# A change to a kernel

A Trainium2 kernel in Tile. Each change is traced through the code before it is run; then its result is given, and at the end why.

## The inputs

From the reference program:

~~~python
D_MODEL = 1024
BATCH = 1
SEQ = 512
DEPTH = 2
MLA_HEADS = 8
MLA_NOPE = 64
MLA_ROPE = 32
MLA_V = 64
Q_LORA = 384
KV_LORA = 256
MLA_WIDTH = MLA_HEADS * MLA_V
DIL_PAIRS = ((128, 1), (512, 4), (2048, 16))
DIL_GROUPS = 3
DIL_HEADS = 8
DIL_HD = 64
DIL_WIDTH = DIL_HEADS * DIL_HD
ROT_DIM = DIL_HD // 4
MIX_WIDTH = MLA_WIDTH + DIL_WIDTH
ROPE_THETA = 500000.0
Q_BLOCK = 128
EPS = 1e-6
IN_SPLITS = (Q_LORA, KV_LORA, MLA_ROPE, MLA_WIDTH, 3 * DIL_GROUPS * DIL_WIDTH, DIL_WIDTH)
IN_WIDTH = Q_LORA + KV_LORA + MLA_ROPE + MLA_WIDTH + 3 * DIL_GROUPS * DIL_WIDTH + DIL_WIDTH
N_EVEN = (DEPTH + 1) // 2
N_ODD = DEPTH // 2
D_MIX = D_MODEL
A_DK = 128
A_DV = 128
A_WIDTH = D_MIX // 2
A_HEADS = A_WIDTH // A_DK
A_IN = 5 * A_WIDTH
HGRN_CHUNK = 32
B_DH = 64
B_WIDTH = D_MIX - A_WIDTH
B_HEADS = B_WIDTH // B_DH
DECAY_LORA = 64
AAA_LORA = 64
GATE_LORA = 128
B_SPLIT = (B_WIDTH, B_WIDTH, B_WIDTH, DECAY_LORA, DECAY_LORA, AAA_LORA, AAA_LORA, GATE_LORA)
C_GROUPS = 4
def setup_inputs(seed=0):
    out = dict(first_inputs(seed))
    for name, value in second_inputs(seed + 1).items():
        if name != "x":
            out[name + "_2"] = value
    return out
def setup_inputs(seed=0):
    import zlib
    import numpy as np
    out = dict(_drawn_inputs(seed))
    spreads = {}
    factors = {'norm_g': 7.219, 'q_norm_g': 8.0, 'kv_norm_g': 8.0, 'final_g_2': 3.053}
    for name, (base, spread) in spreads.items():
        noise = np.random.default_rng([zlib.crc32(name.encode()), seed]).standard_normal(out[name].shape)
        drawn = base * np.exp(spread * noise) if base else spread * noise
        out[name] = __import__('jax').numpy.asarray(drawn.astype(out[name].dtype))
    for name, factor in factors.items():
        out[name] = (out[name] * factor).astype(out[name].dtype)
    return out
~~~

## The kernel

This version passes the check below. Parts that the changes do not touch are left out, as marked.

~~~python
# ... lines 1 to 5 stand in the diff
from concourse import mybir
dt = mybir.dt
F32, F32R, BF16, I32 = dt.float32, dt.float32r, dt.bfloat16, dt.int32
AF = mybir.ActivationFunctionType
ALU = mybir.AluOpType
AX = mybir.AxisListType
PSUM = bass.MemoryType.PSUM
DRAM = bass.MemoryType.DRAM
S = 512
D = 1024
KD = 8
EPS = 1e-6
NEG = -1e30
class Ctx:
    def __init__(self, tc, es, ins):
        self.tc, self.nc, self.es, self.ins = tc, tc.nc, es, ins
        self.uid = 0
        self.fill = []
        self.ready = []
        self.const = es.enter_context(tc.tile_pool(name="const", bufs=1))
# ... lines 26 to 29 left out
        self.pg = es.enter_context(tc.tile_pool(name="pg", bufs=2, space=PSUM))
        self.px = es.enter_context(tc.tile_pool(name="px", bufs=2, space=PSUM))
        self.py = es.enter_context(tc.tile_pool(name="py", bufs=2, space=PSUM))
# ... lines 33 to 35 left out
        self.ones = self.const.tile([128, 128], F32, name="ones")
        nc.vector.memset(self.ones, 1.0)
    def pool(self, es, name, side, bufs=1):
        self.uid += 1
        return es.enter_context(self.tc.tile_pool(name=f"{name}{self.uid}", bufs=bufs, side=side, reuse_waits="tile"))
# ... lines 41 to 48 left out
    def t2(self, name):
        return self.tmp.tile([128, S], F32, name=name, tag="t2", bufs=6)
# ... lines 51 to 54 left out
    def wslab(self, src, shape, raw=None, eng=None):
        nc = self.nc
        if raw is None:
            raw = self.wraw(src, shape)
        hi = self.w.tile(shape, F32R, name="whi", tag="whi")
        lo = self.w.tile(shape, F32R, name="wlo", tag="wlo")
        nc.scalar.activation(hi, raw, AF.Copy)
        (eng or nc.vector).tensor_tensor(lo, raw, hi.bitcast(F32), op=ALU.subtract)
        return hi, lo
    def side(self, n=1):
        for _ in range(n):
            while self.fill:
                try:
                    next(self.fill[0])
                    break
                except StopIteration:
                    self.fill.pop(0)
    def gemm(self, src, xh, xl, KT=KD, w=None):
# ... lines 73 to 76 left out
        w = w or self.wslab(src, [128, KT, 128])
        self.side()
        ps = self.pg.tile([128, S], F32, name="pg", tag="pg")
        self.products(ps, w, (xh, xl), slice(0, S), KT)
        return ps
    def products(self, ps, w, x, t, KT):
        for k in range(KT):
            self.mm3(ps[:, t], w[0][:, k, :], w[1][:, k, :], at(x[0], k)[:, t], at(x[1], k)[:, t], k == 0, k == KT - 1)
    def early(self, ps, w, x, KT):
        mm = self.nc.tensor.matmul
        for hf, t in enumerate(HALVES):
# ... lines 88 to 90 left out
        for hf, t in enumerate(HALVES):
            for k in range(KT):
                mm(ps[:, t], lhsT=w[0][:, k, :], rhs=x[1][:, k, t], start=False, stop=hf == 1 and k == KT - 1)
    def prepare(self, src, raw=None, eng=None):
        pool, tag = ((self.px, "px"), (self.py, "py"), (self.pg, "pg"))[len(self.ready)]
        self.ready.append((self.wslab(src, [128, KD, 128], raw, eng), pool.tile([128, S], F32, name="pe", tag=tag)))
# ... lines 97 to 99 left out
    def mm3(self, out, ah, al, bh, bl, first, last):
        mm = self.nc.tensor.matmul
        mm(out, lhsT=ah, rhs=bh, start=first, stop=False)
        mm(out, lhsT=ah, rhs=bl, start=False, stop=False)
        mm(out, lhsT=al, rhs=bh, start=False, stop=last)
# ... lines 105 to 118 left out
    def colsum(self, accs, ps, n=4):
        for i in range(n):
            for j, a in enumerate(accs):
                self.nc.tensor.matmul(ps[:, i:i + 1], lhsT=a[:, i * 128:(i + 1) * 128], rhs=self.ones[:, 0:1],
                                      start=j == 0, stop=j == len(accs) - 1)
    def bcast_cols(self, col, ps, n=4):
# ... lines 125 to 127 left out
    def rms_bcast(self, tiles, n, eps=EPS):
        nc = self.nc
        acc = self.t2("sqa")
        for j, t in enumerate(tiles):
            if j == 0:
                nc.scalar.activation(acc, t, AF.Square)
            else:
                sq = self.t2("sq")
                nc.scalar.activation(sq, t, AF.Square)
                nc.vector.tensor_tensor(acc, acc, sq, op=ALU.add)
        ps = self.pz.tile([128, 4], F32, name="pst", tag="pz")
# ... lines 139 to 150 left out
    def out_proj_steps(self, pool, W, k0, mix, xcol, gate=None, done=None, norm=None, parts=None):
# ... lines 152 to 161 left out
        for o in range(KD - late):
# ... lines 163 to 172 left out
        if late:
            last = range(KD - late, KD)
            ws = [self.wslab(W[:, o, k0:k0 + n], [128, n, 128]) for o in last]
            ps = [pp.tile([128, S], F32, name="pl", tag=tag) for pp, tag in ((self.pg, "pg"), (self.pg, "pg"), (self.px, "px"))[:late]]
            for hf, t in enumerate(HALVES):
                for j, o in enumerate(last):
# ... lines 179 to 183 left out
                norm.stats(hf)
            norm.finish()
    def add_x(self, x, ps, gate, o):
        if gate is None:
            self.nc.vector.tensor_tensor(x, x, ps, op=ALU.add)
        else:
            self.nc.vector.scalar_tensor_tensor(x, in0=ps, scalar=gate[:, o:o + 1], in1=x, op0=ALU.mult, op1=ALU.add)
def at(x, k):
    return x[k] if isinstance(x, list) else x[:, k, :]
class Norm:
    late = 2
    def __init__(self, c, hp, x, g, shift, first, g2=None):
        self.c, self.hp, self.x, self.g, self.shift, self.first, self.g2 = c, hp, x, g, shift, first, g2
        self.n = 1 if g2 is None else 2
        self.acc = [None] * self.n
        self.sq = [[], []]
        self.halves = 0
        self.pb = [None, None]
        self.us = {}
    def squares(self, out, k, z, t):
        scale = 1.0 if z == 0 else self.g2[:, k:k + 1]
        self.c.nc.scalar.activation(out, self.x[:, k, t], AF.Square, scale=scale)
    def tile(self, k):
        c = self.c
        for z in range(self.n):
            if k == 0:
                acc = c.tmp.tile([128, S], F32, name="sqa", tag="rb", bufs=2)
                for hf, t in enumerate(HALVES):
                    self.sq[hf].append((z, acc[:, t]))
                self.acc[z] = acc
                self.squares(acc, k, z, slice(0, S))
            else:
                sq = c.t2("sq")
                self.squares(sq, k, z, slice(0, S))
                c.nc.vector.tensor_tensor(self.acc[z], self.acc[z], sq, op=ALU.add)
    def half(self, k, hf):
        for z in range(self.n):
            i = self.halves % 2
            if i == 0:
                self.pair = self.c.t2("sq")
# ... lines 224 to 226 left out
            self.sq[hf].append((z, sq))
    def stats(self, hf):
        c, nc, n = self.c, self.c.nc, self.n
        self.halves = 0
        ps = c.py.tile([128, n, 2], F32, name="pst", tag="py")
        for j, (z, a) in enumerate(self.sq[hf]):
            for i in range(2):
                nc.tensor.matmul(ps[:, z, i:i + 1], lhsT=a[:, 128 * i:128 * i + 128], rhs=c.ones[:, 0:1], start=j == 0 and i == 0,
# ... lines 235 to 248 left out
    def begin(self):
        self.hh = self.hp.tile([128, KD, S], F32R, name="hh", tag="hh", bufs=1)
        self.hl = self.hp.tile([128, KD, S], F32R, name="hl", tag="hl", bufs=1)
        self.high(0, range(KD))
    def finish(self):
# ... lines 254 to 259 left out
        self.high(1, range(4, KD))
        self.low(0, range(4, KD))
        c.prepare(self.first[2], eng=c.nc.gpsimd)
        self.low(1, range(KD))
    def high(self, hf, ks):
        nc, t = self.c.nc, HALVES[hf]
        for k in ks:
            if k % 2 == 0:
                pair = self.c.t2("u")
            self.us[hf, k] = u = pair[:, 256 * (k % 2):256 * (k % 2) + 256]
            nc.vector.scalar_tensor_tensor(u, in0=self.x[:, k, t], scalar=self.g[:, k:k + 1], in1=self.pb[hf], op0=ALU.mult, op1=ALU.mult)
            if self.shift is None:
                self.end = nc.scalar.activation(self.hh[:, k, t], u, AF.Copy).ins
            else:
                nc.scalar.activation(self.hh[:, k, t], u, AF.Identity, bias=self.shift[:, k:k + 1])
    def low(self, hf, ks):
        nc, t = self.c.nc, HALVES[hf]
        for k in ks:
            u, h = self.us.pop((hf, k)), self.hh[:, k, t].bitcast(F32)
            if self.shift is not None:
                nc.scalar.activation(u, u, AF.Identity, bias=self.shift[:, k:k + 1])
            nc.gpsimd.tensor_tensor(self.hl[:, k, t], u, h, op=ALU.subtract)
class Scaled:
# ... lines 283 to 285 left out
    def tile(self, k, square=True):
        c, nc = self.c, self.c.nc
        if k == 0:
            self.hh, self.hl = (self.hp.tile([128, KD, S], F32R, name=t, tag=t, bufs=1) for t in ("hh", "hl"))
            self.acc = c.tmp.tile([128, S], F32, name="sqa", tag="rb", bufs=2)
        x, g, h = self.x[:, k, :], self.g[:, k:k + 1], self.hh[:, k, :]
        self.end = nc.scalar.activation(h, x, AF.Copy, scale=g).ins
        nc.vector.scalar_tensor_tensor(self.hl[:, k, :], in0=x, scalar=g, in1=h.bitcast(F32), op0=ALU.mult, op1=ALU.subtract)
        if square:
            self.square(k)
    def square(self, k):
        c, nc = self.c, self.c.nc
        x = self.x[:, k, :]
        sq = c.t2("sq") if k else self.acc
        nc.scalar.activation(sq, x, AF.Square)
        if k:
            nc.vector.tensor_tensor(self.acc, self.acc, sq, op=ALU.add)
    def finish(self):
        c, nc = self.c, self.c.nc
        ps = c.pz.tile([128, 12], F32, name="pst", tag="pz")
        a = self.acc
        sums = lambda o, t: nc.tensor.matmul(o, lhsT=a[:, t], rhs=c.ones[:, 0:1], start=True, stop=True)
        for i in range(4):
# ... lines 309 to 316 stand in the diff
        nc.vector.tensor_scalar(v, ps, 1.0 / D, EPS, op0=ALU.mult, op1=ALU.add)
        self.rc = c.rsqrt(v, 12, tag="rs12", bufs=1)
# ... lines 319 to 324 stand in the diff
    def put(self, hf):
        c, t = self.c, HALVES[hf]
        for k in range(KD):
            o = c.t2("fin")[:, 0:256]
            c.nc.vector.scalar_tensor_tensor(o, in0=self.x[:, k, t], scalar=self.g[:, k:k + 1], in1=self.pb[hf], op0=ALU.mult, op1=ALU.mult)
            c.nc.sync.dma_start(self.hp[:, k, t], o)
    def begin(self):
# ... lines 332 to 334 left out
def block1_mixers(c, l, nm, mixf, side, w0, fill):
    nc, tc = c.nc, c.tc
    hh, hl, rb, rc = nm.hh, nm.hl, nm.rb, nm.rc
    I = c.ins
    W = I["w_in"][l]
    if True:
        gated = set()
        def gate(*ks, dve=False):
            for k in ks:
                ps = c.gemm(I["w_gate"][l][:, k], hh, hl)
                sg = c.t2("sg")
# ... lines 346 to 362 left out
        with ExitStack() as e2:
            mp = c.pool(e2, "mla", side)
            ropem = mp.tile([128, S], F32, name="ropem")
            nc.sync.dma_start(ropem, I["ropem"])
            nc.vector.tensor_tensor(ropem, ropem, rb, op=ALU.mult)
            ropeq = mp.tile([128, 2, S], F32, name="ropeq")
            nc.sync.dma_start(ropeq, I["ropeq"])
            gq = mp.tile([128, 5], F32, name="gq")
# ... lines 371 to 377 stand in the diff
                    nc.vector.tensor_tensor(cf[:, ct, :], ps, rb, op=ALU.mult)
                else:
                    nc.vector.tensor_tensor(kr[0:64], ps[0:64], ropem[0:64], op=ALU.mult)
                    nc.vector.tensor_tensor(kr1[0:64], ps[64:128], ropem[64:128], op=ALU.mult)
                    nc.vector.tensor_tensor(kr[0:64], kr[0:64], kr1[0:64], op=ALU.add)
                    nc.vector.tensor_copy(kr[64:128], kr[0:64])
            rq = c.rms_bcast([cf[:, k, :] for k in range(3)], 384)
            rk = c.rms_bcast([cf[:, k, :] for k in range(3, 5)], 256)
            krh = mp.tile([128, S], F32R, name="krh")
            krl = mp.tile([128, S], F32R, name="krl")
            c.split(krh, krl, kr)
            ch = mp.tile([128, 5, S], F32R, name="ch")
            cl = mp.tile([128, 5, S], F32R, name="cl")
            for k in (3, 4, 0, 1, 2):
                t = cf[:, k, :]
                nc.vector.scalar_tensor_tensor(t, in0=t, scalar=gq[:, k:k + 1], in1=rq if k < 3 else rk,
# ... lines 394 to 419 stand in the diff
                    qf = c.t2("qf")
                    nc.vector.tensor_tensor(qf, ps, ropeq[:, e, :], op=ALU.mult)
                    qh = mp.tile([128, S], F32R, name="qh", tag="qh", bufs=2)
# ... lines 423 to 428 stand in the diff
                    for i in range(4):
                        sl = slice(i * 128, (i + 1) * 128)
                        sc = c.px.tile([128, S], F32, name="sc", tag="px")
                        c.mm3(sc, qh[:, sl], ql[:, sl], kh[:, e, :], kl[:, e, :], True, True)
                        m = c.sm.tile([128, 3], F32, name="mst", tag="mst", bufs=6)
                        nc.vector.tensor_reduce(m[:, 0:1], sc, axis=AX.X, op=ALU.max)
                        nc.vector.tensor_scalar(m[:, 0:1], m[:, 0:1], -scale, None, op0=ALU.mult)
                        pe = mp.tile([128, S], F32, name="pe", tag="pe", bufs=3)
                        nc.scalar.activation(pe, sc, AF.Exp, bias=m[:, 0:1], scale=scale, accum_out=m[:, 1:2])
# ... lines 438 to 444 left out
                for kt in range(4):
                    for e in range(2):
                        nc.tensor.matmul(po[64 * e:64 * e + 64], lhsT=vm[:, kt, p * 128 + 64 * e:p * 128 + 64 * e + 64],
                                         rhs=pts[e][:, kt, :], start=kt == 0, stop=kt == 3)
                put(p, po)
        with ExitStack() as e2:
            dp = c.pool(e2, "dil", side)
            dd = c.dram
            roped = dp.tile([128, 2, S], F32, name="roped")
            nc.sync.dma_start(roped, I["roped"])
            nc.vector.tensor_tensor(roped, roped, rb.rearrange("p (o t) -> p o t", o=1).to_broadcast([128, 2, S]), op=ALU.mult)
            dmask = dp.tile([128, 5, 256], F32, name="dmask")
            nc.sync.dma_start(dmask, I["dmask"])
# ... lines 458 to 485 stand in the diff
                qk0l = dp.tile([128, 2, S], F32R, name="qk0l", tag="qk0l", bufs=2)
                qk12 = dp.tile([128, 2, 2, S], F32, name="qk12", tag="qk12", bufs=2)
                qk[p] = qk0h, qk0l, qk12
                for gi in range(3):
                    for j in range(2):
                        ps = c.gemm(I["w_dqk"][l][:, 6 * p + 2 * gi + j], hh, hl)
                        sh = c.t2("shf")
                        xr = c.t2("xr")
# ... lines 494 to 496 left out
                        if gi == 0:
                            nc.vector.tensor_tensor(xr, xr, sh, op=ALU.add)
                            c.split(qk0h[:, j, :], qk0l[:, j, :], xr)
                        else:
                            nc.vector.tensor_tensor(qk12[:, j, gi - 1, :].rearrange("p (r j) -> p r j", r=4),
# ... lines 502 to 504 left out
            def attention(p):
                qk0h, qk0l, qk12 = qk.pop(p)
                po = c.pz.tile([128, S], F32, name="po", tag="pz")
                for e in range(2):
# ... lines 509 to 511 left out
                    nm = dp.tile([128, 2, 4], F32, name="nm", tag="nm", bufs=2)
                    pp = dp.tile([128, 4, S], F32, name="pp", tag="pp", bufs=2)
                    for i in range(4):
# ... lines 515 to 517 left out
                        c.mm3(sc[:, 0:256], qk0h[eb, 0, tq], qk0l[eb, 0, tq], qk0h[eb, 1, w0:w0 + 256],
                              qk0l[eb, 1, w0:w0 + 256], True, True)
                        for gi in range(2):
                            nc.tensor.matmul(sc[:, 256 + 128 * gi:384 + 128 * gi], lhsT=qk12[eb, 0, gi, tq],
                                             rhs=qk12[eb, 1, gi, tq], start=True, stop=True)
# ... lines 523 to 526 left out
                        nc.vector.tensor_scalar(nm[:, :, i], st[:, 0, :, i], -0.125, None, op0=ALU.mult)
                        for z in range(2):
                            pz = pp[:, i, 256 * z:256 * z + 256]
                            nc.scalar.activation(pz, pz, AF.Exp, bias=nm[:, z, i:i + 1], scale=0.125,
# ... lines 531 to 545 left out
                    nc.scalar.activation(fa[:, 1:3], fa[:, 1:3], AF.Exp, scale=0.125)
# ... lines 547 to 552 left out
                    for i in range(4):
# ... lines 554 to 559 left out
                        for j, (o, r0, n, vt) in enumerate(blocks):
# ... lines 561 to 570 left out
                        pts.append((pt, blocks))
                    for i in range(4):
                        pt, blocks = pts[i]
                        for j, (o, r0, n, vt) in enumerate(blocks):
                            nc.tensor.matmul(po[eb, 128 * i:128 * i + 128], lhsT=v0[r0:r0 + n, vt, hcol],
                                             rhs=pt[r0:r0 + n, j, :], start=i == 0 and j == 0, stop=False)
                    for i in range(4):
                        pt, _ = pts[i]
                        for j in range(2):
                            nc.tensor.matmul(po[eb, i::4], lhsT=v12[:, j, i, hcol], rhs=pt[:, 2 + j, :],
                                             start=False, stop=i == 3 and j == 1)
                put(4 + p, po)
            steps = chain.from_iterable(operands(p) for p in range(4))
            for p in range(4):
                for _ in range(6 + QL if p == 0 else 6):
                    next(steps, None)
# ... lines 587 to 593 left out
def adaln(c, sc, l, s, place):
    nc, I = c.nc, c.ins
# ... lines 596 to 599 left out
    for j in range(24):
        w = place()
        nc.sync.dma_start(w, I["ada_w"][l, s][:, j])
        nc.vector.tensor_tensor_reduce(w, in0=w, in1=sc, scale=1.0, scalar=0.0, op0=ALU.mult, op1=ALU.add, accum_out=mod[:, j:j + 1])
# ... lines 604 to 607 left out
    nc, I = c.nc, c.ins
# ... lines 609 to 623 left out
def padded(c, pool, ps, bufs=2):
# ... lines 625 to 640 left out
    nc, I = c.nc, c.ins
# ... lines 642 to 661 left out
def rwkv_lora(c, rp, pp, R, hh, hl):
    nc, W = c.nc, c.ins["w_rw"]
    for ct, n in enumerate(("th", "ad", "gd")):
        ps = c.gemm(W[:, ct], hh, hl)
        o = c.t2("rlo") if n == "th" else R["gd"] if n == "gd" else rp.tile([128, S], F32, name=n)
# ... lines 667 to 676 left out
def rwkv_g(c, rp, pp, R, P, hh, hl):
    out = []
    for j, n in enumerate("rkv"):
        ct = 3 + 3 * P + j
        ps = c.gemm(c.ins["w_rw"][:, ct], hh, hl)
        o = rp.tile([128, S], F32, name=n, tag=n, bufs=2)
        rwkv_mix(c, pp, R, ps, ct, o)
        out.append(o)
    R[P] = {"rkv": out}
def rwkv_p(c, rp, R, P):
# ... lines 687 to 699 left out
    sq = c.t2("ksq")
# ... lines 701 to 703 left out
    ss = c.t2("kss")
    nc.vector.tensor_scalar(ss, pb, 1e-12, None, op0=ALU.add)
    y = c.t2("kry")
    nc.scalar.activation(y, ss, AF.Ln)
    nc.scalar.activation(y, y, AF.Exp, scale=-0.5)
# ... lines 709 to 718 left out
    for d in range(2):
        rows = slice(64 * d, 64 * d + 64)
        ps = c.py.tile([128, S], F32, name="pa", tag="py")
        nc.tensor.matmul(ps, lhsT=L["rwkv_a2"][rows], rhs=R["ad"][rows], start=True, stop=True)
        a = ra.tile([128, S], F32, name="ra", tag="ra", bufs=2)
        nc.scalar.activation(a, ps, AF.Sigmoid, bias=R["rwkv_a0"][:, d, P:P + 1])
        as_.append(a)
    AB = ra.tile([128, 2, 8, 64], F32, name="AB", tag="AB", bufs=1)
    for d in range(2):
        ps = c.py.tile([128, S], F32, name="pw", tag="py")
        nc.tensor.matmul(ps, lhsT=w2[:, d, :], rhs=R["th"][d], start=True, stop=True)
# ... lines 730 to 733 left out
def rwkv_a(c, rp, R, P):
# ... lines 735 to 739 left out
    bon = c.t2("bon")
    DD, RT, U = [], [], []
    for d in range(2):
# ... lines 743 to 747 left out
        nc.scalar.activation(eL[:, :, o1:o1 + 64], cum, AF.Exp, scale=-KAP)
        eN = c.t2("eN")
        nc.scalar.activation(ch64(eN), cum, AF.Exp, scale=KAP)
        dd = rp.tile([128, 8], F32, name=f"DD{d}", tag=f"DD{d}", bufs=2)
        nc.gpsimd.tensor_copy(dd, eL[:, :, 0 if bwd else 64])
        DD.append(dd)
# ... lines 754 to 770 left out
        RT.append(rt)
        at = c.t2("at")
# ... lines 773 to 777 left out
        U.append(u)
# ... lines 779 to 803 left out
        for z, src in enumerate((at, BK[:, 0], BK[:, 1])):
# ... lines 805 to 807 left out
            dst = u[z][:, :, 0:64] if z == 0 else u[z][:, :, 64:128]
            nc.scalar.activation(dst, pt.rearrange("p i (e f) -> p (i e) f", e=2), AF.Copy)
# ... lines 810 to 813 left out
def rwkv_t(c, rp, R, P):
# ... lines 815 to 822 left out
    nc.scalar.activation(flat(Dx), flat(AB)[:, :, 0:32], AF.Copy, scale=m0)
# ... lines 824 to 831 left out
    bl = c.t2("bl").rearrange("p (s i) -> p s i", s=16)
    nc.vector.transpose(out=bl, in_=BB.rearrange("p d a (h s) -> p s (d a h)", h=2))
    Lt = c.t2("Lt").rearrange("p (c z j) -> p c z j", c=16, z=2)
# ... lines 835 to 840 left out
    prod = c.t2("prod")
    Mx = c.t2("Mx")[:, 0:64]
# ... lines 843 to 846 left out
        M = lambda b: Mx[:, b * n // 2:b * n // 2 + n * n].rearrange("p (i j) -> p i j", i=n)
# ... lines 848 to 867 left out
    M = Dl
    for z in range(2):
        ps = c.px.tile([128, 2, 8, 32], F32, name="pst", tag="px")
# ... lines 871 to 887 left out
    for z in range(4):
        nc.scalar.activation(T[:, 0, :, 32 * z:32 * z + 32], X[0], AF.Copy, scale=half[:, 3, z:z + 1])
    nc.vector.tensor_tensor(T[:, 1].rearrange("p a (z c) -> p a z c", z=4), X[1].rearrange("p a (o c) -> p a o c", o=1).to_broadcast([128, 8, 4, 32]),
                            half[:, 3:4, 0:4].rearrange("p o (z c) -> p o z c", c=1).to_broadcast([128, 8, 4, 32]), op=ALU.mult)
    M = off[:, 0]
    for z in range(2):
        ps = c.px.tile([128, 8, 32], F32, name="pst", tag="px")
# ... lines 895 to 912 left out
def rwkv_c1(c, rp, R, P):
# ... lines 914 to 917 left out
    for d in range(2):
        G = rp.tile([128, 8, 64], F32, name="G", tag=f"G{d}", bufs=1)
        H = rp.tile([128, 8, 128], F32, name="H", tag=f"GH{d}", bufs=1)
        Gs.append(G)
        Hs.append(H)
# ... lines 923 to 942 left out
    for d in range(2):
        G, (_, U2, U3) = Gs[d], Q["U"][d]
        MT.append(rp.tile([128, 4, 2, 64], F32, name=f"MT{d}", tag=f"MT{d}", bufs=1))
# ... lines 946 to 955 left out
        St.append(rp.tile([128, 8, 64], F32, name=f"St{d}", tag=f"St{d}", bufs=1))
    for d in range(2):
        E = Q["U"][d][2]
        pss = []
        for q in range(2):
# ... lines 961 to 966 left out
            pss.append(ps)
        KV.append(E.rearrange("p (i q) f -> p i q f", q=2)[:, :, :, 64:128])
# ... lines 969 to 972 left out
def rwkv_c2(c, rp, R, P):
# ... lines 974 to 976 left out
    for n in range(7):
        for d in range(2):
            ch = n if d == 0 else 7 - n
# ... lines 980 to 992 left out
def rwkv_c3(c, rp, R, P, store):
# ... lines 994 to 1000 left out
    ps = c.py.tile([128, 8, 64], F32, name="psv", tag="py")
# ... lines 1002 to 1008 left out
    for e in range(2):
        eb = slice(64 * e, 64 * e + 64)
        ps = c.py.tile([128, 4, 64], F32, name="psy", tag="py")
        for i in range(4):
            for q in range(2):
                ch = 2 * i + q
# ... lines 1015 to 1047 left out
def hgrn_fill(c, hh, hl, spill):
    nc = c.nc
    for h in range(4):
        if h % 2 == 0:
            s = h // 2
            wv = [c.wslab(c.ins["w_hi"][:, s, 4 * hf:4 * hf + 4], [128, 4, 256]) for hf in range(2)]
            for i in range(4):
                ps = c.pg.tile([128, 256], F32, name="pgv", tag="pg")
                tok = slice(128 * i, 128 * i + 128)
# ... lines 1057 to 1107 left out
def hgrn_prep(c, ha, H, h, d):
# ... lines 1109 to 1124 left out
    nc.scalar.activation(ch3(e2), cum, AF.Exp, scale=-1.0)
# ... lines 1126 to 1138 left out
    cs = slice(0, 3) if bwd else slice(1, 4)
    blk = lambda t: t.rearrange("p (b c t) -> p b c t", b=4, c=4)
    nc.gpsimd.tensor_copy(blk(qb)[:, :, order[0]], blk(qd)[:, :, order[0]])
    nc.gpsimd.tensor_tensor(blk(qb)[:, :, cs], blk(qd)[:, :, cs], pre[:, :, cs].rearrange("p b (c t) -> p b c t", t=1).to_broadcast([128, 4, 3, 32]), op=ALU.mult)
    return qd, ki, kk, dec, pre, qb
def hgrn_states(c, H, u, h, d, prep):
# ... lines 1145 to 1151 left out
    ps = c.py.tile([128, 4, 128], F32, name="phs", tag="py")
# ... lines 1153 to 1155 left out
    for j in range(1, 4):
# ... lines 1157 to 1162 left out
        cs = slice(4 - j, 4) if bwd else slice(0, j)
        nc.vector.tensor_tensor(kb[:, :, cs], kb[:, :, cs], dec[:, :, i:i + 1].rearrange("p b (c t) -> p b c t", t=1).to_broadcast([128, 4, j, 32]), op=ALU.mult)
# ... lines 1165 to 1169 left out
    ps = c.px.tile([128, 4, 128], F32, name="phk", tag="px")
# ... lines 1171 to 1177 left out
def hgrn_out(c, H, h, parts):
    nc = c.nc
    iv, vh = H["iv"][h // 2], slice(128 * (h % 2), 128 * (h % 2) + 128)
    ps = c.pz.tile([128, 4, 128], F32, name="pho", tag="pz")
# ... lines 1182 to 1187 left out
    ob = c.t2("hob").rearrange("p (i v) -> p i v", i=4)
    nc.scalar.activation(ob, ps, AF.Copy)
    sq = c.t2("hosq")
# ... lines 1191 to 1201 left out
def conformer_in(c, dp, hh, hl):
    nc, I = c.nc, c.ins
    hds = []
    for j in range(4):
        ps = c.gemm(I["cd_w_in"][:, 8 + j], hh, hl)
        sg = c.t2("csg")
        nc.scalar.activation(sg, ps, AF.Sigmoid)
        ps = c.gemm(I["cd_w_in"][:, 4 + j], hh, hl)
# ... lines 1210 to 1213 left out
        hds.append(hd)
    return hds
def conformer_conv(c, dp, hp, hds):
# ... lines 1217 to 1221 left out
    dh, dl = (hp.tile([128, 32, 128], F32R, name="cdg", tag=t, bufs=1) for t in ("hh", "hl"))
    flat = lambda t: t[:, 26:].rearrange("p a b -> p (a b)")[:, 0:S + 30]
    hh, hl = flat(dh), flat(dl)
    c.split(hh, hl, hds[3])
    wh = dp.tile([128, 31], F32R, name="cwh")
    wl = dp.tile([128, 31], F32R, name="cwl")
    c.split(wh, wl, cw[:, 3])
    for d, w in ((dh, wh), (dl, wl)):
# ... lines 1230 to 1232 left out
    for t in range(n):
        x = slice(CT + t, CT + t + S)
        c.mm3(pc, dh[:, t], dl[:, t], hh[:, x], hl[:, x], t == 0, t == n - 1)
# ... lines 1236 to 1242 left out
def conformer_norm(c, dp, acc, mixf):
# ... lines 1244 to 1246 left out
    sm = c.t2("csm")
# ... lines 1248 to 1250 left out
    ps = c.pz.tile([128, 4], F32, name="pst", tag="pz")
# ... lines 1252 to 1261 left out
    for j in range(4):
        t = c.t2("cn")
        nc.vector.scalar_tensor_tensor(t, in0=acc[:, j], scalar=lg[:, j:j + 1], in1=rb, op0=ALU.mult, op1=ALU.mult)
        nc.scalar.activation(mixf[:, 4 + j, :], t, AF.Silu, bias=lb[:, j:j + 1])
def fourier(c, dp, hh, hl, mixf):
    nc, I = c.nc, c.ins
# ... lines 1268 to 1277 left out
    for g in range(4):
        ps = c.gemm(I["cd_w_in"][:, g], hh, hl)
        uf = c.t2("fu")
# ... lines 1281 to 1286 left out
        for i in range(4):
            ps = c.px.tile([128, 256], F32, name="psf", tag="px")
            t = slice(128 * i, 128 * i + 128)
            c.mm3(ps, uh[:, t], ul[:, t], CH, CL, True, True)
            nc.scalar.activation(ah[:, i], ps, AF.Copy)
            nc.vector.tensor_tensor(al[:, i], ps, ah[:, i].bitcast(F32), op=ALU.subtract)
        ps = c.pz.tile([128, S], F32, name="psf2", tag="pz")
        for k in range(8):
            cs = slice(128 * (k // 4), 128 * (k // 4) + 128)
            c.mm3(ps, ah[:, k % 4, cs], al[:, k % 4, cs], DH[:, k], DL[:, k], k == 0, k == 7)
        nc.scalar.activation(mixf[:, g, :], ps, AF.Copy)
def ffn(c, fp, l, hh, hl, xT, norm):
    nc, I = c.nc, c.ins
# ... lines 1300 to 1304 left out
    for hf in range(2):
        hid = []
        for jj in range(11):
            j = 11 * hf + jj
            ps = c.gemm(I["ffn_up"][l][:, 2 * j], hh, hl)
            p = padded(c, fp, ps)
            u = c.t2("fu")
            taps3(c, u, p, cw[:, j, 0:1], cw[:, j, 1:2], cw[:, j, 2:3], cb[:, j:j + 1])
            nc.scalar.activation(u, u, AF.Silu)
            ps = c.gemm(I["ffn_up"][l][:, 2 * j + 1], hh, hl)
# ... lines 1315 to 1318 left out
            hid.append((th, tl))
# ... lines 1320 to 1324 left out
        def products(ps, t, w1, w2):
            for k in range(11):
                (wh, wl), i = (w1, k) if k < 8 else (w2, k - 8)
                c.mm3(ps[:, t], wh[:, i], wl[:, i], hid[k][0][:, t], hid[k][1][:, t], k == 0, k == 10)
        for o in range(KD - late):
            c.side()
            w1 = c.wslab(W[:, o, k0:k0 + 8], [128, 8, 128])
            w2 = c.wslab(W[:, o, k0 + 8:k0 + 11], [128, 3, 128])
            ps = c.pg.tile([128, S], F32, name="pg", tag="pg")
# ... lines 1334 to 1337 left out
    w1 = [c.wslab(W[:, o, k0:k0 + 8], [128, 8, 128]) for o in (6, 7)]
    w2 = c.wslab(W[:, 6:8, k0 + 8:k0 + 11], [128, 2, 3, 128])
    ps = [c.pg.tile([128, S], F32, name="pg", tag="pg") for _ in range(2)]
    for z, t in enumerate(HALVES):
        for j, o in enumerate((6, 7)):
# ... lines 1343 to 1353 left out
def weave(*streams):
    its = [chain.from_iterable(x) for x in streams]
    while its:
        for it in list(its):
            try:
                next(it)
            except StopIteration:
                its.remove(it)
def build(tc, I, out):
    nc = tc.nc
    with ExitStack() as es:
        c = Ctx(tc, es, I)
        c.mod = {}
        A, B = "left", "right"
        eh, ex, ea = ExitStack(), ExitStack(), ExitStack()
        xd = I["x"]
        def gvec(src):
            g = c.sm.tile([128, KD], F32, name="gv", tag="gv")
            nc.sync.dma_start(g, src)
            return g
        def to_dram(xT):
            xd = c.dram.tile([128, KD, S], F32, name="xd", tag="xd", bufs=2)
            for k in range(KD):
                nc.sync.dma_start(xd[:, k], xT[:, k])
            return xd
        def places():
# ... lines 1380 to 1383 left out
            return c.pool(ex, "xp", A).tile([128, KD, S], F32, name="xT")
        def load_x(norm, *spec):
            nonlocal xT, nm
            xT = places()
            nc.sync.dma_start(xT, xd)
            nm = norm(c, hp, xT, *spec)
# ... lines 1390 to 1393 left out
        nc.scalar.activation(c.sm.tile([128, 1], F32, name="warm", tag="warm", bufs=1), c.ones[:, 0:1], AF.Copy)
        nm = Scaled(c, hp, xT, g)
        w0 = [c.w.tile([128, KD, 128], t, name=n, tag=n) for n, t in (("wraw", F32), ("whi", F32R), ("wlo", F32R))]
        for k0, k1 in ((0, 1), (1, 2), (2, 4), (4, 6), (6, 8)):
# ... lines 1398 to 1402 left out
            for k in range(k0, k1):
                nm.tile(k, False)
        w0 = [w0[1:], c.wslab(I["w_in"][0][:, 1], [128, KD, 128])]
        for k in range(KD):
            nm.square(k)
        nm.finish()
        final_g = c.load_const("final_g", [128, KD])
# ... lines 1410 to 1415 left out
        for l in range(2):
            ex.close()
            prev = nm
            with ExitStack() as em:
                xp = c.pool(em, "mixf", B)
                mixf = xp.tile([128, KD, S], F32, name="mixf")
                prev.factors(xp)
                def fill(place):
                    nonlocal sc
                    sc = sc or silu_c(ap)
                    return adaln(c, sc, 0, l, place)
                block1_mixers(c, l, prev, mixf, B, w0 if l == 0 else None, fill)
                mp = c.pool(em, "mp", B)
# ... lines 1429 to 1432 left out
                c.out_proj(mp, I["w_out"][l], 0, [mixf[:, k] for k in range(KD)], x, norm=nm)
            xd = to_dram(xT)
        ea.close()
        def m2(hh, hl, em, side, spec):
            mixb = c.dram.tile([128, 3, S], F32, name="mixb")
            last = []
            def store(P, t):
                if P < 3:
                    nc.sync.dma_start(mixb[:, P], t)
                else:
                    last.append(t)
# ... lines 1444 to 1447 left out
            fill = hgrn_fill(c, hh, hl, spill)
            eg = ExitStack()
            def more(n):
                for _ in range(n):
                    next(fill, None)
# ... lines 1453 to 1455 left out
            def head(h):
# ... lines 1457 to 1462 left out
                elif h == 1:
# ... lines 1464 to 1471 left out
                if h % 2 == 0:
                    H["iv"].append(c.load(hp_, f"iv{h}", [128, 4, 256], spill[:, h:h + 2].rearrange("p i (j v) -> p (i j) v", j=2)))
# ... lines 1474 to 1476 left out
            def prep(u):
                preps.append(hgrn_prep(c, H["pool"], H, *units[u]))
            def states(u):
# ... lines 1480 to 1483 left out
                parts.append(hgrn_states(c, H, u, *units[u], preps[u]))
# ... lines 1485 to 1488 left out
            g = lambda P: rwkv_g(c, ra, ra, R, P, hh, hl)
            rwkv_lora(c, ra, ra, R, hh, hl)
# ... lines 1491 to 1525 left out
            xn = c.dram.tile([128, KD, S], F32, name="xn")
            pb = c.pg.tile([128, S], F32, name="psb", tag="pg")
# ... lines 1528 to 1530 left out
            def x_in(o):
                t = c.t2("xo")
# ... lines 1533 to 1536 left out
            for k in range(4):
                for t, tag in ((mh, "V" if k % 2 else "RT0"), (ml, "bonus" if k % 2 else "RT1")):
                    t.append(rp.tile([128, S], F32R, name="mhl", tag=tag, bufs=2))
                src = c.load(c.tmp, "mixb", None, mixb[:, k], tile=c.t2("mixb")) if k < 3 else last[0]
                c.split(mh[k], ml[k], src)
            half = c.out_proj_steps(None, W, 4, [None] * 4, x_in, gate, lambda o, t: nc.sync.dma_start(xn[:, o], t), parts=(mh, ml))
            next(half)
            for u in range(8):
# ... lines 1545 to 1551 left out
                for _ in range(HH[u]):
                    next(half, None)
                if u % 2:
                    k = u // 2
                    hgrn_out(c, H, k, parts[u - 1:u + 1])
                    if k % 2 == 0:
                        t = [rp.tile([128, 2, S], F32R, name="mhl", tag=f"U2{z}", bufs=2) for z in range(2)]
                        for z in range(2):
                            ah.append(t[z][:, 0])
                            al.append(t[z][:, 1])
# ... lines 1562 to 1568 left out
            c.out_proj(None, W, 0, [None] * 4, x, gate, nm, parts=(ah, al))
            e2.close()
        def m3(hh, hl, em, side, spec):
            mixf = c.pool(em, "mixf", side).tile([128, KD, S], F32, name="mixf")
            W, gate = I["cd_w_out"], c.mod[1, 0][:, 2, :]
            mp = c.pool(em, "mp", side)
            with ExitStack() as e2:
                dp = c.pool(e2, "cd", side)
                cv = conformer_in(c, dp, hh, hl)
                fourier(c, dp, hh, hl, mixf)
# ... lines 1579 to 1581 left out
                c.out_proj(mp, W, 0, [mixf[:, k] for k in range(4)], x, gate)
            c.out_proj(mp, W, 4, [mixf[:, k] for k in range(4, 8)], x, gate, nm)
        for l, mx in enumerate((m2, m3)):
            ex.close()
            prev = nm
            with ExitStack() as em:
                mx(prev.hh, prev.hl, em, B, (*modulation(c, l, 1), [I["ffn_up"][l][:, k] for k in range(3)]))
            prev = nm
            if l == 0:
                nm = Norm(c, hp, xT, None, None, [I["cd_w_in"][:, k] for k in (8, 4, 9)])
            else:
                nm = Final(c, out, xT, gvec(I["final_g2"]), None, None)
            with ExitStack() as e2:
                fp = c.pool(e2, "ffn", B)
                if l == 0:
                    sc = silu_c(fp)
                    place = lambda: fp.tile([128, 1024], F32, name="adaw", tag="adaw", bufs=2)
                    c.fill += [adaln(c, sc, 1, 0, place), adaln(c, sc, 1, 1, place)]
                for _ in ffn(c, fp, l, prev.hh, prev.hl, xT, nm):
                    if l == 0:
                        c.side(48)
                        nm.g, nm.shift = modulation(c, 1, 0)
            if l == 0:
                xd = to_dram(xT)
        ex.close()
        eh.close()
HALVES = (slice(0, 256), slice(256, 512))
NF = (0, 1)
# ... lines 1610 to 1616 stand in the diff
HG = (2, 1)
HH = (3, 1, 1, 1, 1, 1, 0, 0)
NFS = ((2, 0, 2, 2, 0), (2, 0, 0, 2, 1), (2, 0, 0, 1, 0), (1, 3, 4, 1, 3))
SWAP = list(range(16, 32)) + list(range(16))
SHUF = list(range(32))
for _i in range(8):
    SHUF[_i], SHUF[_i + 8] = _i + 8, _i
# ... lines 1624 to 1627 left out
def shape_constants():
# ... lines 1629 to 1631 left out
    one = np.ones((64, S), np.float32)
# ... lines 1633 to 1635 left out
    rc = np.ones((128, S), np.float32)
    rs = np.zeros((128, S), np.float32)
    for b in (0, 64):
        rc[b:b + 16] = np.concatenate([cd, cd], 1).T
        rs[b:b + 16] = np.concatenate([-sd, sd], 1).T
    roped = np.stack([rc, rs], 1)
    dmask = np.zeros((128, 5, 256), np.float32)
    q = np.arange(128)[:, None]
    for i, w0 in enumerate((0, 64, 192, 256)):
# ... lines 1645 to 1665 left out
    K, N = w.shape
# ... lines 1667 to 1670 left out
def layout_block1(inp):
    o = {}
    o["x"] = np.ascontiguousarray(np.asarray(inp["x"])[0].T.reshape(KD, 128, S).transpose(1, 0, 2))
# ... lines 1674 to 1677 left out
    w_in, w_uk, w_uv, w_uq, w_dv, w_gate, w_dqk, w_out = ([] for _ in range(8))
    for l in range(2):
        w = np.asarray(inp["w_in"][l])
        kr = w[:, 640:672]
        w_in.append(slab(np.concatenate([w[:, 0:640], kr, kr, kr[:, swp], kr[:, swp]], 1)))
        w_gate.append(slab(np.concatenate([w[:, 672:1184], w[:, 5792:6304]], 1)))
        dil = w[:, 1184:5792].reshape(1024, 3, 3, 8, 64)
        w_dv.append(slab(np.concatenate([dil[:, g, 2].reshape(1024, 512) for g in range(3)], 1), 256))
        w_dqk.append(slab(np.concatenate([dil[:, g, j, 2 * p:2 * p + 2].reshape(1024, 128)
                                          for p in range(4) for g in range(3) for j in range(2)], 1)))
        ukv = np.asarray(inp["w_ukv"][l]).reshape(256, 8, 128)
        w_uk.append(slab(ukv[:, :, 0:64].reshape(256, 512), 128))
        w_uv.append(slab(ukv[:, :, 64:].reshape(256, 512), 512)[:, 0])
# ... lines 1691 to 1695 left out
        w_uq.append(slab(np.concatenate(cols, 1)))
        w_out.append(slab(np.asarray(inp["w_out"][l])))
    for k, v in (("w_in", w_in), ("w_uk", w_uk), ("w_uv", w_uv), ("w_uq", w_uq), ("w_dv", w_dv), ("w_gate", w_gate),
# ... lines 1699 to 1743 left out
def kernel(**inputs):
    import concourse.bacc as bacc
    from concourse.bass_utils import run_bass_kernel_spmd
# ... lines 1747 to 1750 left out
    out = nc.dram_tensor("out_0_dram", (128, KD, S), F32, kind="ExternalOutput").ap()
# ... lines 1752 to 1756 left out
~~~

## The check

Each version is built for the chip and then run in the instruction-level simulator with its race detector on. The run must end, and the outputs must be finite and agree with the reference within bounds. A version can fail by a data race, a semaphore race, a deadlock, NaN or inf, wrong values, a read of memory that it has not written, or a refusal by the build. The simulator fills memory that was never written with NaN and refuses most reads of bytes that still belong to an earlier tile. Tile gives a tile its slot at its first write; tiles of one tag take their slots in the order in which the code first writes them, while other ready work may be reordered; a deadlock over slots is found when the kernel is built.

## Change 1, to the kernel above

~~~diff
--- before.py
+++ after.py
@@ -1,5 +1,5 @@
 from contextlib import ExitStack
-from itertools import chain
+from itertools import chain, cycle
 import numpy as np
 import concourse.bass as bass
 import concourse.tile as tile
@@ -309,8 +309,8 @@
             sums(ps[:, i:i + 1], slice(128 * i, 128 * i + 128))
         for i in range(3):
             sums(ps[:, 4 + i:5 + i], slice(128 * i + 64, 128 * i + 192))
-        for q in range(2):
-            sums(ps[64 * q:64 * q + 64, 7:8], slice(448, 512))
+        for q, t in ((slice(0, 64), slice(0, 64)), (slice(64, 128), slice(448, 512))):
+            sums(ps[q, 7:8], t)
         for i in range(4):
             sums(ps[:, 8 + i:9 + i], slice(i, 512, 4))
         v = c.sm.tile([128, 12], F32, name="rv", tag="rvs", bufs=1)
@@ -319,6 +319,10 @@
         self.pb = c.pz.tile([128, S], F32, name="psb", tag="pz")
         c.bcast_cols(self.rc, self.pb)
     def factors(self, pool):
+        self.ends = [pool.tile([128, KD, 128], F32R, name=f"ends{z}") for z in "hl"]
+        for e, h in zip(self.ends, (self.hh, self.hl)):
+            for q, t in enumerate((slice(0, 64), slice(448, 512))):
+                self.c.nc.gpsimd.tensor_copy(e[:, :, 64 * q:64 * q + 64], h[:, :, t].bitcast(F32))
         self.rb = pool.tile([128, S], F32, name="rbx")
         self.c.nc.scalar.activation(self.rb, self.pb, AF.Copy)
 class Final(Norm):
@@ -371,7 +375,7 @@
             nc.sync.dma_start(gq, I["qkv_g"][l])
             cf = mp.tile([128, 5, S], F32, name="cf", tag="ptm", bufs=2)
             kr = mp.tile([128, S], F32, name="kr")
-            kr1 = mp.tile([128, S], F32, name="kr1")
+            kr1 = c.t2("kr1")
             for ct in range(6):
                 ps = c.gemm(W[:, ct], hh, hl, w=w0.pop(0) if w0 else None)
                 if ct < 5:
@@ -394,26 +398,19 @@
                                                op0=ALU.mult, op1=ALU.mult)
                 c.split(ch[:, k, :], cl[:, k, :], t)
             gate(*GT[0], dve=GD[0])
-            uvh, uvl = c.wslab(I["w_uv"][l], [128, 2, 512])
-            vm = mp.tile([128, 4, 512], F32, name="vm")
-            for i in range(4):
-                ps = c.pg.tile([128, S], F32, name="pg", tag="pg")
-                for k in range(2):
-                    c.mm3(ps, ch[:, 3 + k, i * 128:(i + 1) * 128], cl[:, 3 + k, i * 128:(i + 1) * 128],
-                          uvh[:, k, :], uvl[:, k, :], k == 0, k == 1)
-                nc.scalar.activation(vm[:, i, :], ps, AF.Copy)
             scale = float(96.0 ** -0.5)
+            khl = [[mp.tile([128, 2, S], F32R, name=f"k{z}{i}") for z in "hl"] for i in range(2)]
             for p in range(4):
-                kh = mp.tile([128, 2, S], F32R, name="kh", tag="kh", bufs=2)
-                kl = mp.tile([128, 2, S], F32R, name="kl", tag="kl", bufs=2)
+                kh, kl = khl[p % 2]
                 ps = c.gemm(I["w_uk"][l][:, p], ch[:, 3:5], cl[:, 3:5], 2)
                 for e in range(2):
                     n = slice(64 * e, 64 * e + 64)
                     r = slice(64 - 64 * e, 128 - 64 * e)
                     nc.scalar.activation(kh[n, e, :], ps[n], AF.Copy)
                     nc.vector.tensor_tensor(kl[n, e, :], ps[n], kh[n, e, :].bitcast(F32), op=ALU.subtract)
-                    nc.scalar.activation(kh[r, e, :], krh[r].bitcast(F32), AF.Copy)
-                    nc.gpsimd.tensor_copy(kl[r, e, :], krl[r].bitcast(F32))
+                    if p < 2:
+                        nc.scalar.activation(kh[r, e, :], krh[r].bitcast(F32), AF.Copy)
+                        nc.gpsimd.tensor_copy(kl[r, e, :], krl[r].bitcast(F32))
                 pts = []
                 for e in range(2):
                     ps = c.gemm(I["w_uq"][l][:, 2 * p + e], ch, cl, 3)
@@ -423,6 +420,14 @@
                     ql = mp.tile([128, S], F32R, name="ql", tag="ql", bufs=2)
                     c.split(qh, ql, qf)
                     if (p, e) == (0, 0):
+                        uvh, uvl = c.wslab(I["w_uv"][l], [128, 2, 512])
+                        vm = mp.tile([128, 4, 512], F32, name="vm")
+                        for i in range(4):
+                            ps = c.pg.tile([128, S], F32, name="pg", tag="pg")
+                            for k in range(2):
+                                c.mm3(ps, ch[:, 3 + k, i * 128:(i + 1) * 128], cl[:, 3 + k, i * 128:(i + 1) * 128],
+                                      uvh[:, k, :], uvl[:, k, :], k == 0, k == 1)
+                            nc.scalar.activation(vm[:, i, :], ps, AF.Copy)
                         gate(*GT[1], dve=GD[1])
                     pt = mp.tile([128, 4, S], F32, name="ptm", tag="ptm", bufs=2)
                     pts.append(pt)
@@ -458,28 +463,26 @@
             v0 = dp.tile([128, 4, 512], F32, name="v0")
             v12 = dp.tile([128, 2, 4, 512], F32, name="v12")
             V = I["w_dv"][l]
-            c.fill.append(fill(lambda: dp.tile([128, 1024], F32, name="adaw", tag="qk0h", bufs=2)))
+            tags = cycle(("qk0h", "qk0l"))
+            c.fill.append(fill(lambda: dp.tile([128, 1024], F32, name="adaw", tag=next(tags), bufs=2)))
             for gi in range(3):
                 for s in range(2):
                     wv = [c.wslab(V[:, 2 * gi + s, 4 * hf:4 * hf + 4], [128, 4, 256]) for hf in range(2)]
                     c.side(VS[2 * gi + s])
                     cs = slice(256 * s, 256 * s + 256)
-                    for i in range(5 if gi == 0 else 4):
-                        n, o, vt = 128, 0, i
-                        if gi == 0:
-                            a, b = (0, 64) if i == 0 else (128 * i - 64, min(128 * i + 64, 512))
-                            tok, n = slice(a, b), b - a
-                            if i == 4:
-                                o, vt = 64, 0
+                    for i in range(4):
+                        if gi:
+                            h, t, j = (hh, hl), slice(i, 512, 4), 8 + i
+                        elif i:
+                            h, t, j = (hh, hl), slice(128 * i - 64, 128 * i + 64), 3 + i
                         else:
-                            tok = slice(i, 512, 4)
+                            h, t, j = nm.ends, slice(0, 128), 7
                         ps = c.pg.tile([128, 256], F32, name="pgv", tag="pg")
                         for k in range(KD):
-                            c.mm3(ps[0:n], hh[:, k, tok], hl[:, k, tok], wv[k // 4][0][:, k % 4, :], wv[k // 4][1][:, k % 4, :],
-                                  k == 0, k == KD - 1)
-                        dst = v0[o:o + n, vt, cs] if gi == 0 else v12[:, gi - 1, i, cs]
-                        j = (0, 4, 5, 6, 7)[i] if gi == 0 else 8 + i
-                        nc.scalar.activation(dst, ps[0:n], AF.Copy, scale=rc[0:n, j:j + 1])
+                            wh, wl = wv[k // 4]
+                            c.mm3(ps, h[0][:, k, t], h[1][:, k, t], wh[:, k % 4, :], wl[:, k % 4, :], k == 0, k == KD - 1)
+                        dst = v0[:, i, cs] if gi == 0 else v12[:, gi - 1, i, cs]
+                        nc.scalar.activation(dst, ps, AF.Copy, scale=rc[:, j:j + 1])
             qk = {}
             def operands(p):
                 qk0h = dp.tile([128, 2, S], F32R, name="qk0h", tag="qk0h", bufs=2)
@@ -1610,7 +1613,7 @@
 HB = {0: (0,), 3: (1, 2, 3)}
 XE = lambda nc: nc.vector
 CT = 8
-VS = (4,4,4,4,4,4)
+VS = (0, 4, 4, 5, 5, 6)
 GD = (1, 1, 1)
 GT = ((0, 1, 2, 3), (), ())
 QL = 1
~~~

### Trace

1. Hunks in order.
 - The import adds `cycle`.
 - `Scaled.finish`: column 7 of the 12-column `pz` tile now takes tokens 0..63 in rows 0..63, and 448..511 in rows 64..127.
 - `factors`: two new [128, 8, 128] F32R tiles, `endsh` and `endsl`, in the mixf pool, filled by four GpSimd copies.
 - `kr1` moves from the mla pool to tag `t2`.
 - The `vm` block moves from before the p loop to (p, e) == (0, 0). `kh`/`kl` become four fixed tiles, whose rope rows are written only for p < 2.
 - `adaw` alternates between tags `qk0h` and `qk0l`.
 - The V loop takes four trips for gi == 0 instead of five.
 - `VS` changes.

2. Column 7. The pairs give `sums(ps[0:64, 7:8], slice(0, 64))` and `sums(ps[64:128, 7:8], slice(448, 512))`. Each lhsT has 64 columns, so each output is 64 partitions, starting at 0 and at 64, as the old outputs did. Could the second `start=True` damage the first? The Trainium skill's PSUM page says that a starting matmul clears bits, not data, and over the quadrants it writes. Every sum here is a single matmul, so nothing accumulates onto a cleared bit. All 128 rows of column 7 are written before `tensor_scalar(v, ps, ...)`.

3. Who else reads column 7? The old V loop used `rc[0:64, 7]` for tokens 448..511 and column 0 for tokens 0..63. `bcast_cols` defaults to n=4, so columns 0..3. The only printed reader of column 7 is the rewritten V loop.

4. `ends`. Each tile is 8 x 128 x 4 = 4096 bytes per partition. q=0 writes columns 0:64 from tokens 0:64, and q=1 writes 64:128 from 448:512, for all eight k. Both tiles are therefore fully written. Operands are SBUF only, legal for GpSimd. The output is F32R and the input a bitcast F32, the same form as `nc.gpsimd.tensor_copy(kl[r, e, :], krl[r].bitcast(F32))`. The values are already F32R, so a second rounding leaves them alone.

5. Are `hh` and `hl` filled when `factors` runs? `Scaled.tile(k)` writes `self.hh[:, k, :]` and `self.hl[:, k, :]` for every k. For l=0 the k0..k1 ranges cover 0 to 7 ahead of `prev.factors(xp)`. For l=1 the tile calls sit in `out_proj` with `norm=nm`, partly unprinted but ahead of `factors`. The GpSimd copies read tracked tiles, so Tile adds the waits on ScalarE and VectorE, and the later matmuls wait on GpSimd. `xp` lives until `em` closes, beyond the V loop.

6. The name `nm.ends` inside `block1_mixers`: does `nm = dp.tile([128, 2, 4], ...)` hide it? That assignment is inside `def attention(p)`, hence local to it. The V loop is in the outer body, where `nm` is still the parameter `prev`, a `Scaled` in both trips (only it has `factors`).

7. `kr1`. It is first written at ct == 5 and last read by the add two lines later. No t2 tile is written in between, since `c.fill` is not appended to until the dil section and the gates come after. Slot order under `t2` is kr1, then the `sqa` of `rms_bcast`; with six slots nothing pins it. Rows 0:64 alone are written and read.

8. `khl`. Names are kh0, kl0, kh1, kl1, each 4096 bytes; the total of 16 KiB equals the old two tags times two. p=0: tile 0, nope rows 0:64 of e=0 and 64:128 of e=1; rope rows 64:128 of e=0 and 0:64 of e=1. p=1: the same in tile 1. p=2: tile 0, with only the nope rows rewritten. Do the rope rows survive? The writes to `kh[n, e, :]` never touch r, and `krh`/`krl` do not depend on p, so p=2 and p=3 read the right rope values. Overwriting nope rows at p=2 while p=0's `mm3(sc, ...)` may still read them is a write-after-read on one tile, which Tile orders from its access history.

9. `vm`. The block now runs after `c.split(qh, ql, qf)`; it rebinds `ps`, `i`, `k`. Does anything after it need the old `ps`? The next printed lines create `pt`, then `sc`; `qf` has already consumed `ps`. `i` is reset by `for i in range(4)`. The first use of `vm` is the `po` matmul after the e loop of p=0, so it is written first. The uv slab is 2 x 512 x 4 = 4096 bytes, the same as other slabs, and `pg` tiles are evacuated one by one; no long hold forms a slot cycle.

10. `adaw`. A [128, 1024] F32 tile is 4096 bytes, equal to `qk0l`'s [128, 2, 512]. `VS` sums: 0+4+4+5+5+6 = 24, as 6 x 4 did, so all 24 `place()` calls come in the V loop before `operands` first writes either tag, if each step yields once; the yield line is unprinted. Tags go qk0h, qk0l, qk0h, qk0l, two slots each; j=4 waits for j=0's reduce, which depends on nothing later. `side(0)` does nothing. No wait cycle appears.

11. V loop. gi=0, i=0: `h = nm.ends`, t = 0:128, j = 7; output rows 0:64 are tokens 0..63 and rows 64:128 are 448..511, stored to `v0[:, 0, cs]`. That is the old layout, where i == 4 went to o=64, vt=0. i=1: tokens 64:192, j=4; column 4 sums `slice(64, 192)`. i=3: tokens 320:448, j=6, column 6 sums the same. gi=2, i=3: `slice(3, 512, 4)`, j=11, into `v12[:, 1, 3, cs]`. All outputs are 128 x 256 fp32, 1 KiB of one bank. `h`, `t`, `j`, `wh`, `wl` are new outer locals; `operands` still uses `hh`, `hl`, which stay unchanged.

12. Space. The mixf pool grows by 8 KiB; the mla section gives back 2 KiB from `kr1`, so its peak rises by 6 KiB, and the dil section's by 8 KiB. The bufs of `w` and several dil tiles are unprinted, so the total cannot be formed. A refusal for space stays the one open point.

13. Weighing. Values, scales, layouts and tracked orders agree at every changed place. The riskiest new access is the reading of stale rope rows at p=2 and 3, closed by `if p < 2:` together with `khl[p % 2]`. The expectation is a pass, with a small chance of no space at the build.

Verdict before the run: it passes the check (chance of passing: 85 in 100).

### Result

The version passed the check.

## Why change 1 passed

A near version was refused by the build:

~~~text
AssertionError: matmul: the stationary operand (lhsT) lowers to [[512, 128], [448, 2], [1, 64]], which must be a [K, M] pattern with exactly one free dimension (got 3 dims including the partition dim); slice or rearrange lhsT so its free dims merge (the compiler back end: "RHS AP can only have one free dimension")
  line 1752, in kernel: build(tc, aps, out)
  line 1407, in build: nm.finish()
  line 314, in finish: nc.tensor.matmul(ps[:, 7:8], lhsT=ends(a), rhs=c.ones[:, 0:1], start=True, stop=True)
~~~

From that version to this one (the hunks that bear on the fault; one other is left out):

~~~diff
--- before.py
+++ after.py
@@ -191,6 +191,4 @@
 def at(x, k):
     return x[k] if isinstance(x, list) else x[:, k, :]
-def ends(x):
-    return x.rearrange("p (c t) -> p c t", t=64)[:, 0:8:7, :]
 class Norm:
     late = 2
@@ -312,5 +310,6 @@
         for i in range(3):
             sums(ps[:, 4 + i:5 + i], slice(128 * i + 64, 128 * i + 192))
-        nc.tensor.matmul(ps[:, 7:8], lhsT=ends(a), rhs=c.ones[:, 0:1], start=True, stop=True)
+        for q, t in ((slice(0, 64), slice(0, 64)), (slice(64, 128), slice(448, 512))):
+            sums(ps[q, 7:8], t)
         for i in range(4):
             sums(ps[:, 8 + i:9 + i], slice(i, 512, 4))
@@ -321,4 +320,8 @@
         c.bcast_cols(self.rc, self.pb)
     def factors(self, pool):
+        self.ends = [pool.tile([128, KD, 128], F32R, name=f"ends{z}") for z in "hl"]
+        for e, h in zip(self.ends, (self.hh, self.hl)):
+            for q, t in enumerate((slice(0, 64), slice(448, 512))):
+                self.c.nc.gpsimd.tensor_copy(e[:, :, 64 * q:64 * q + 64], h[:, :, t].bitcast(F32))
         self.rb = pool.tile([128, S], F32, name="rbx")
         self.c.nc.scalar.activation(self.rb, self.pb, AF.Copy)
@@ -470,12 +473,13 @@
                     for i in range(4):
                         if gi:
-                            tok, j = slice(i, 512, 4), 8 + i
+                            h, t, j = (hh, hl), slice(i, 512, 4), 8 + i
+                        elif i:
+                            h, t, j = (hh, hl), slice(128 * i - 64, 128 * i + 64), 3 + i
                         else:
-                            tok, j = slice(128 * i - 64, 128 * i + 64), 3 + i if i else 7
-                        row = lambda h, k: ends(h[:, k, :]) if (gi, i) == (0, 0) else h[:, k, tok]
+                            h, t, j = nm.ends, slice(0, 128), 7
                         ps = c.pg.tile([128, 256], F32, name="pgv", tag="pg")
                         for k in range(KD):
-                            c.mm3(ps, row(hh, k), row(hl, k), wv[k // 4][0][:, k % 4, :], wv[k // 4][1][:, k % 4, :],
-                                  k == 0, k == KD - 1)
+                            wh, wl = wv[k // 4]
+                            c.mm3(ps, h[0][:, k, t], h[1][:, k, t], wh[:, k % 4, :], wl[:, k % 4, :], k == 0, k == KD - 1)
                         dst = v0[:, i, cs] if gi == 0 else v12[:, gi - 1, i, cs]
                         nc.scalar.activation(dst, ps, AF.Copy, scale=rc[:, j:j + 1])
~~~

The place most easily broken is the V matmul for gi == 0, i == 0, whose 128 stationary columns are tokens 0..63 and 448..511. Taken straight from `hh`, those are two runs of 64 set 448 elements apart, and the two runs do not merge into one free dimension.

This version gathers them first: `tensor_copy(e[:, :, 64 * q:64 * q + 64], h[:, :, t].bitcast(F32))` fills `nm.ends`, and `h, t, j = nm.ends, slice(0, 128), 7` gives a contiguous lhsT of 128 columns. For the sums, `sums(ps[q, 7:8], t)` uses two lhsT slices of 64 columns each.

The near version passed `lhsT=ends(a)`, where `ends` was `x.rearrange("p (c t) -> p c t", t=64)[:, 0:8:7, :]`. The build refused it with `[[512, 128], [448, 2], [1, 64]]`: the stationary operand must have exactly one free dimension. That rule comes from the message. The refusal fell in `finish`; the near version's `row` lambda used the same pattern on `hh` and `hl`, but the build did not get that far.

On a chip. No chip run of this version is shown, and a pass in the simulator leaves that open.

The trace in hindsight. The forecast was right. Steps 2, 4 and 11 decided it: two 64-column sums, full filling of `ends`, and the match of column 7 with the rows of `v0`. They checked coverage and values, but no step checked that lhsT has one free dimension, the rule that the near version broke; "Each lhsT has 64 columns" only comes close.

Step 13 is not borne out on "reading of stale rope rows" as "the riskiest new access": the near version broke at lhsT in `finish`, before the build reached the `khl` code. Step 11 is false on `t` and `j` as "new outer locals": the kernel before the change already assigned `t = cf[:, k, :]` and a `j` in the V loop, which does no harm here. Step 7 is off on "two lines later": the add that reads `kr1` is the line right after its write.

Step 10 rested on an unprinted yield, and step 12 on unprinted pool sizes. The result settles the space doubt and shows that no deadlock arose; it does not show how often `adaln` yields.

To carry over. When a matmul's stationary operand is to gather separated token ranges, check that its free dimensions merge into one; if not, look for a contiguous copy that is fully written first, or separate matmuls per range.
